# A change to a kernel

A Trainium2 kernel in raw Bass. Each change is traced through the code before it is run; then its result is given, and at the end why.

## The inputs

From the reference program:

~~~python
D_MODEL = 1024
BATCH = 1
SEQ = 256
DEPTH = 2
GRID_W = 64
ROPE_THETA = 10000.0
EPS = 1e-6
Q_BLOCK = 128
MLA_HEADS = 8
MLA_Q_LORA = 256
MLA_KV_LORA = 128
MLA_NOPE = 64
MLA_ROPE = 32
MLA_V = 64
MLA_QK = MLA_NOPE + MLA_ROPE
GQA_HEADS = 8
GQA_KV_HEADS = 2
GQA_HEAD_DIM = 64
POOL_WINDOWS = (2, 4, 8, 16)
POOL_GROUPS = 4
POOL_GROUP = 128
POOL_WIDTH = POOL_GROUPS * POOL_GROUP
N_BRANCH = 3
MLA_OUT = MLA_HEADS * MLA_V
GQA_OUT = GQA_HEADS * GQA_HEAD_DIM
D_FF = 2816
CONV_W = 3
IN_SIZES = (MLA_Q_LORA, MLA_KV_LORA, MLA_ROPE,
            GQA_HEADS * GQA_HEAD_DIM, GQA_KV_HEADS * GQA_HEAD_DIM, GQA_KV_HEADS * GQA_HEAD_DIM,
            POOL_WIDTH, N_BRANCH * D_MODEL)
IN_WIDTH = (MLA_Q_LORA + MLA_KV_LORA + MLA_ROPE
            + (GQA_HEADS + 2 * GQA_KV_HEADS) * GQA_HEAD_DIM
            + POOL_WIDTH + N_BRANCH * D_MODEL)
PLE_DIM = 256
HEAD_DIM = 64
DIFF_HEADS = 4
DSA_HEADS = 8
IDX_HEADS = 8
IDX_DIM = 64
TOPK_MAX = 256
N_GROUPS = 4
D_EXPERT = 256
def setup_inputs(seed=0):
    out = dict(first_inputs(seed))
    for name, value in second_inputs(seed + 1).items():
        if name != "x":
            out[name + "_2"] = value
    return out
def setup_inputs(seed=0):
    import zlib
    import numpy as np
    out = dict(_drawn_inputs(seed))
    spreads = {}
    factors = {'mla_q_norm_g': 2.944,
     'mla_q_head_g': 2.921,
     'mla_k_head_g': 2.713,
     'gqa_q_head_g': 3.018,
     'gqa_k_head_g': 2.96,
     'ffn_conv_b': 2.801,
     'diff_subln_g_2': 8.0,
     'ln1_g_2': 2.866,
     'ln1_b_2': 2.937,
     'b_route_group_2': 8.0,
     'b_route_expert_2': 8.0,
     'ln2_g_2': 3.539,
     'ln2_b_2': 3.038}
    for name, (base, spread) in spreads.items():
        noise = np.random.default_rng([zlib.crc32(name.encode()), seed]).standard_normal(out[name].shape)
        drawn = base * np.exp(spread * noise) if base else spread * noise
        out[name] = __import__('jax').numpy.asarray(drawn.astype(out[name].dtype))
    for name, factor in factors.items():
        out[name] = (out[name] * factor).astype(out[name].dtype)
    return out
~~~

## The kernel

This version passes the check below. Parts that the changes do not touch are left out, as marked.

~~~python
from contextlib import ExitStack
import numpy as np
import concourse.bass as bass
from concourse import mybir
F32 = mybir.dt.float32
F32R = mybir.dt.float32r
I32 = mybir.dt.int32
ACT = mybir.ActivationFunctionType
ALU = mybir.AluOpType
AX_X = mybir.AxisListType.X
P = 128
S = 256
T = S // P
D = 1024
KD = D // P
# ... lines 16 to 20 left out
GQA_H, GQA_KV, HD = 8, 2, 64
# ... lines 22 to 31 left out
DIFF_H, DSA_H, IDX_H = 4, 8, 8
# ... lines 33 to 41 left out
C_GA = C_IW + IDX_H
C_ATT = C_GA
RING = 3
CHUNK = 2048
CAP = 32
BE = P // CAP
QE = 4
QB = QE // BE
NQ = N_E // QE
KX = 512 // (QE * CAP)
NX = KD // KX
# ... lines 53 to 57 left out
FFN_TURN = (6, 2, (1, 1, 2, 2, 0, 0))
# ... lines 59 to 74 left out
class LayerSignals:
    SHARED = ("dve_chain", "hi_ready", "lo_ready", "chunk_used")
# ... lines 77 to 85 left out
class Chain:
    def __init__(self, eng, done):
        self.eng, self.done, self.n, self.i, self.per = eng, done, 0, None, 0
    def __call__(self, ins):
        self.n += 1
        ins.then_inc(self.done, 1)
        self.eng.wait_ge(self.done, later(self.n, self.i, self.per))
# ... lines 93 to 98 left out
class Lots:
    def __init__(self, order, filled, drained, before=None):
        count = list(before.count) if before else [0] * len(filled)
        self.count = count
        self.filled_s, self.drained_s, self.use = filled, drained, {}
        for name, lot in order:
            self.use[name] = (lot, count[lot])
            count[lot] += 1
    def claim(self, pe, name, i=None, per=0):
        self.wait_before(pe, name, i, per)
        return self.use[name][0]
    def filled(self, name):
        return self.filled_s[self.use[name][0]]
    def drained(self, name):
        return self.drained_s[self.use[name][0]]
    def wait_filled(self, eng, name, i=None, per=0):
        lot, n = self.use[name]
        eng.wait_ge(self.filled_s[lot], later(n + 1, i, per))
        return lot
    def wait_before(self, eng, name, i=None, per=0):
        lot, n = self.use[name]
        if n:
            eng.wait_ge(self.drained_s[lot], later(n, i, per))
    def wait_drained(self, eng, name, i=None, per=0):
        lot, n = self.use[name]
        eng.wait_ge(self.drained_s[lot], later(n + 1, i, per))
class Stream:
    def __init__(self, K, L, names, widths, ends, loads, turn, free_after, wide_from=None, fourth=None,
                 by_pool=(), before=None):
        self.K, self.L, self.names, self.width, self.ends = K, L, names, widths, ends
# ... lines 129 to 132 left out
        self.landed, self.ready, self.used, self.before = {}, {}, {}, {}
        self.raw_slot, self.raw_free = {}, {}
        slot, ready, used = (list(before.slots), before.chunks, before.uses) if before else ([0] * (RING + 1), 0, 0)
        last = [None] * RING
        wide = self.at[wide_from] if wide_from else len(names)
        for j, n in enumerate(names):
# ... lines 139 to 144 left out
            ready += 1
            self.landed[n], self.ready[n], self.before[n] = slot[raw], ready, last[r]
            self.raw_slot[n] = raw
            self.raw_free[n] = (self.ready[last[r]] if last[r] else 0) if q < RING else ready - 4
# ... lines 149 to 152 left out
        self.slots, self.chunks, self.uses = slot, ready, used
        self.ring = RING if wide_from is None else RING + 1
        self.next_hi = self.next_lo = 0
        self.by_pool = by_pool
# ... lines 157 to 165 left out
    def wait_used(self, eng, name, i=None):
        if name in self.ends:
            lot = self.L.use[self.ends[name]][0]
# ... lines 169 to 174 left out
    def split_hi(self, act, name, i=None):
        K, r, n = self.K, self.slot(name), self.columns(name)
        act.wait_ge(self.arrived(name), later(self.landed[name], i, 16 * self.turn_chunks // self.ring))
        for other in self.free_after.get(name, [self.before[name]] if self.before[name] else []):
            if other in self.at:
                self.wait_used(act, other, i)
            else:
                self.L.wait_filled(act, other, i, self.turn_lots[self.L.use[other][0]])
        act.activation(K.hi[:, r, 0:n], self.raw(name)[:, 0:n], ACT.Copy).then_inc(K.sig["hi_ready"], 1)
    def split_lo(self, dve, name, i=None):
        K, r, n = self.K, self.slot(name), self.columns(name)
        dve.wait_ge(K.sig["hi_ready"], later(self.ready[name], i, self.turn_chunks))
        dve.tensor_tensor(K.lo[:, r, 0:n], self.raw(name)[:, 0:n], K.hi[:, r, 0:n].bitcast(F32),
                          ALU.subtract).then_inc(K.sig["lo_ready"], 1)
    def hi_to(self, act, name, n=0):
        while self.next_hi <= min(self.at[name] + n, len(self.names) - 1):
            if self.names[self.next_hi]:
                self.split_hi(act, self.names[self.next_hi])
            self.next_hi += 1
    def lo_to(self, dve, name, n=0):
        while self.next_lo <= min(self.at[name] + n, len(self.names) - 1):
            chunk = self.names[self.next_lo]
            if chunk and chunk not in self.by_pool:
                self.lo_in_order(dve, chunk, self.names[self.next_lo - 1] in self.by_pool)
            self.next_lo += 1
    def lo_by_pool(self, pool):
        for chunk in self.by_pool:
            self.lo_in_order(pool, chunk, self.names[self.at[chunk] - 1] not in self.by_pool)
    def lo_in_order(self, eng, chunk, after_other):
        if after_other and self.ready[chunk] > 1:
            eng.wait_ge(self.K.sig["lo_ready"], self.ready[chunk] - 1)
        self.split_lo(eng, chunk)
    def parts(self, pe, name, i=None):
        K, r = self.K, self.slot(name)
        pe.wait_ge(K.sig["lo_ready"], later(self.ready[name], i, self.turn_chunks))
        return K.hi[:, r, :], K.lo[:, r, :]
    def done(self, last, name):
        if name not in self.ends:
            last.then_inc(self.K.sig["chunk_used"], 1)
# ... lines 214 to 234 left out
        self.ps = [ctx.enter_context(nc.psum_tensor(f"lot{n}", [P, 2, 512], F32)) for n in range(4)]
    def signals(self, sig):
        self.sig = sig
        self.landed = [sig[f"landed{r}"] for r in range(RING + 1)]
        self.filled = [sig[f"filled{n}"] for n in range(6)]
# ... lines 240 to 242 left out
        K = Layer()
        K.nc, K.A, K.ps = self.nc, self.A, self.ps
        K.raw, K.hi, K.lo, K.x, K.ident, K.stat = self.raw, self.hi, self.lo, self.x, self.ident, self.stat
        K.landed, K.filled, K.drained = self.landed, self.filled, self.drained
        K.sig = LayerSignals(self.sig, n)
# ... lines 248 to 255 left out
def token_product(K, ST, pe, out, xT, name, start, stop, k0, kn, n, tiles=range(T), c0=0, cn=None, i=None):
    w = [v[:, 0:kn * n].rearrange("p (k c) -> p k c", k=kn) for v in ST.parts(pe, name, i)]
    cn = n if cn is None else cn
    for t in tiles:
        for k in range(kn):
            last = mm3(pe, out(t), [v[:, k0 + k, t * P:(t + 1) * P] for v in xT],
                       [v[:, k, c0:c0 + cn] for v in w], start and k == 0, stop and k == kn - 1)
    return last
def project(K, L, ST, pe, name, chunks, n, xT, kn=4, turned=()):
    lot = L.claim(pe, name)
    for c, chunk in enumerate(chunks):
        for half in turned[c:c + 1] if len(chunks) > 1 else turned:
            L.wait_drained(pe, half)
        last = token_product(K, ST, pe, lambda t: K.ps[lot][:, t, 0:n], xT, chunk, c == 0, c == len(chunks) - 1,
                             c * kn, kn, n)
        ST.done(last, chunk)
    last.then_inc(L.filled(name), 1)
def transpose_x(K, L, pe, src, names, normed=None):
# ... lines 274 to 276 left out
        lot = L.claim(pe, name)
# ... lines 278 to 285 left out
def act_hi(K, L, act, name, dst, src=None):
    lot = L.wait_filled(act, name)
    act.activation(dst, flat(K.ps[lot][:, :, :]) if src is None else src(lot), ACT.Copy)\
       .then_inc(K.sig[f"hi_{name}"], 1)
def dve_lo(K, L, dve, name, dst, hi, src=None):
    lot = L.use[name][0]
# ... lines 292 to 294 left out
class Attention:
    def __init__(self, K, L, tag, units, q, k, v, scale, p, pt, mask=None, out=None, norms=None):
        self.K, self.L, self.tag, self.units = K, L, tag, units
# ... lines 298 to 313 left out
        lot = self.L.claim(pe, f"{self.tag}S{u}")
# ... lines 315 to 322 left out
        K, L, tag = self.K, self.L, self.tag
# ... lines 324 to 351 left out
        K = self.K
# ... lines 353 to 388 left out
    def seen(self, *tiles):
        if self.mask is None:
            return [[a for a in tiles]]
        return [[a[:, :, t, 0:n] for a in tiles] for t, n in enumerate(self.keys)]
# ... lines 393 to 406 left out
    def exps(self, act, u, last_turned=None):
        K, L, tag = self.K, self.L, self.tag
# ... lines 409 to 413 left out
        lot = L.use[f"{tag}S{u}"][0]
# ... lines 415 to 424 left out
        K, L, tag = self.K, self.L, self.tag
# ... lines 426 to 444 left out
        K, L, tag = self.K, self.L, self.tag
        neg = K.stat[:, 208:216].rearrange("p (b n) -> p b n", b=2)
        top = K.stat[:, 216:220]
        lot = L.wait_filled(dve, f"{tag}S{u}")
# ... lines 449 to 474 left out
        K, L, tag = self.K, self.L, self.tag
# ... lines 476 to 524 left out
def ffn_load(K, ST, sp, steps, source):
    def load(name, i=None):
        ST.may_load(sp, name, i)
        e = true_step(int(name[1:]), i)
        sp.dma_start(ST.raw(name).rearrange("p (k c) -> p k c", k=T if name[0] == "D" else KD),
# ... lines 530 to 538 left out
def ffn_pe(K, L, ST, pe, steps, xT, h):
    def hidden(e, i=None):
        lot = L.claim(pe, f"H{e}", i, 1)
        for bank, name in enumerate((f"G{e}", f"U{e}")):
            w = [v[:, 0:CHUNK].rearrange("p (k c) -> p k c", k=KD) for v in ST.parts(pe, name, i)]
            for f in range(2):
                for k in range(KD):
                    last = mm3(pe, K.ps[lot][:, bank, f * S:(f + 1) * S], [v[:, k, f * P:(f + 1) * P] for v in w],
                               [v[:, k, :] for v in xT], k == 0, k == KD - 1)
            ST.done(last, name)
# ... lines 549 to 637 left out
        last = dve.bn_stats(stats[:, t, c, :], K.x[:, t, c * 512:(c + 1) * 512])
    link(last)
def moments(K, dve, link):
    stats = K.stat[:, 176:200].rearrange("p (t c n) -> p t c n", t=T, c=2)
    both = K.stat[:, 226:230].rearrange("p (t n) -> p t n", t=T)
    for t in range(T):
        last = dve.bn_aggr(both[:, t, :], stats[:, t, :, :])
    link(last)
    return both[:, :, 0:1], both[:, :, 1:2]
# ... lines 647 to 668 left out
def moments_of(K, dve, link, t):
    both = K.stat[:, 226:230].rearrange("p (t n) -> p t n", t=T)
    link(dve.bn_aggr(both[:, t, :], K.stat[:, 176:200].rearrange("p (t c n) -> p t c n", t=T, c=2)[:, t, :, :]))
    return both[:, t, 0:1], both[:, t, 1:2]
# ... lines 673 to 687 left out
def transpose_tile(K, L, pe, src, name, t, normed):
    lot = L.claim(pe, name)
    dst = flat(K.ps[lot][:, :, :])
    for k in range(KD):
        if k % 4 == 0 and normed is not None:
            pe.wait_ge(normed, 2 * t + k // 4 + 1)
        last = pe.transpose(dst[:, k * P:(k + 1) * P], src[:, t, k * P:(k + 1) * P], K.ident[:, :])
    last.then_inc(L.filled(name), 1)
def by_feature(K, lot):
    return flat(K.ps[lot][:, :, :]).rearrange("p (k s) -> p k s", k=KD)
# ... lines 698 to 715 left out
class OneTiles:
    def __init__(self, K):
        K.base = K.floor
# ... lines 719 to 725 left out
        self.hT_hi = tile("hT_hi", [P, KD, S], F32R)
        self.hT_lo = tile("hT_lo", [P, KD, S], F32R)
# ... lines 728 to 760 left out
def block_one(K, M, layer):
    nc, A, sig, st = K.nc, K.A, K.sig, K.stat
# ... lines 763 to 773 left out
    L = Lots(order, K.filled, K.drained)
    ST = Stream(K, L, names, ONE_WIDTHS, ONE_ENDS | ffn_ends(FF_STEPS), {}, FFN_TURN, {},
                by_pool=())
    K.h = M.conv[:, 1, :, :]
    hT = (M.hT_hi, M.hT_lo)
# ... lines 779 to 827 left out
    with nc.Block() as block:
# ... lines 829 to 852 left out
        def _(pe):
            transpose_x(K, L, pe, M.tmp, ("xT0", "xT1"), sig["n1_normed"])
            project(K, L, ST, pe, "lat", ("lat0", "lat1"), LATENT, hT, turned=("xT0", "xT1"))
            project(K, L, ST, pe, "gkv", ("gkv",), 2 * GQA_KV * HD, hT, kn=KD)
            gq = L.claim(pe, "gq")
            last = token_product(K, ST, pe, lambda t: K.ps[gq][:, t, :], hT, "gq0", True, False, 0, 4, 512)
            ST.done(last, "gq0")
# ... lines 860 to 866 left out
            token_product(K, ST, pe, lambda t: K.ps[gq][:, t, :], hT, "gq1", False, True, 4, 4, 512)\
# ... lines 868 to 870 left out
            for name, chunk, n, k0, kn in (("q", "uq", MLA_H * MLA_QK, 0, 2), ("kv", "ukv", MLA_H * 2 * HD, 2, 1)):
                for t in range(T):
                    lot = L.claim(pe, f"{name}{t}")
                    for bank in range(2):
                        c0, cn = bank * 512, min(512, n - bank * 512)
                        last = token_product(K, ST, pe, lambda t: K.ps[lot][:, bank, 0:cn], cT, chunk, True, True,
                                             k0, kn, n, tiles=(t,), c0=c0, cn=cn)
                    last.then_inc(L.filled(f"{name}{t}"), 1)
            project(K, L, ST, pe, "pool", ("pool0", "pool1"), 512, hT)
# ... lines 880 to 884 left out
            project(K, L, ST, pe, "g4", ("g4a", "g4b"), 512, hT)
# ... lines 886 to 894 left out
            project(K, L, ST, pe, "g5", ("g5a", "g5b"), 512, hT)
# ... lines 896 to 903 left out
            project(K, L, ST, pe, "g2", ("g2a", "g2b"), 512, hT)
# ... lines 905 to 920 left out
            def gate_half(g, t, c):
                if c == 0:
                    L.claim(pe, f"g{g}t{t}")
                chunk = f"g{g}{'ab'[c]}"
                last = token_product(K, ST, pe, lambda t: K.ps[3][:, 1, :], hT, chunk, c == 0, c == 1,
                                     4 * c, 4, 512, tiles=(t,))
                if c == 1:
                    last.then_inc(L.filled(f"g{g}t{t}"), 1)
                elif t == 1:
                    ST.done(last, chunk)
            def branch_tile(name, t, xT):
                L.claim(pe, f"{name}t{t}")
                token_product(K, ST, pe, lambda t: K.ps[3][:, 1, :], xT, name, True, True, 0, 4, 512, tiles=(t,))\
# ... lines 934 to 937 left out
            project(K, L, ST, pe, "g3", ("g3a", "g3b"), 512, hT)
# ... lines 939 to 994 left out
            def branch_m(c, t):
                if t == 0:
                    L.claim(pe, f"bm{c}")
                token_product(K, ST, pe, lambda t: K.ps[c][:, t, :], (M.mT_hi, M.mT_lo), f"bm{c}", True, True, 0, 4, 512,
                              tiles=(t,)).then_inc(L.filled(f"bm{c}") if t else sig["bm_first"], 1)
# ... lines 1000 to 1008 left out
            def out_part(c, k, t):
                return token_product(K, ST, pe, lambda t: K.ps[(3, 0)[t]][:, c, :], hT, f"wo{c}{k}", k == 0, k == 1,
                                     4 * k, 4, 512, tiles=(t,))
# ... lines 1012 to 1021 left out
            ST.done(out_part(0, 0, 1), "wo00")
# ... lines 1023 to 1027 left out
            ST.done(out_part(1, 0, 1), "wo10")
            ST.done(out_part(0, 1, 1), "wo01")
# ... lines 1030 to 1034 left out
            ffn_pe(K, L, ST, pe, FF_STEPS, hT, (M.h_hi, M.h_lo))
        @block.scalar
        def _(act):
# ... lines 1038 to 1124 left out
            for u, after in enumerate(("bg1", "bm0", "bm1", None)):
# ... lines 1126 to 1129 left out
                if after:
                    ST.hi_to(act, after)
# ... lines 1132 to 1159 left out
            def last_step():
                e = FF_STEPS - 1
                lot = L.use[f"H{e}"][0]
# ... lines 1163 to 1179 left out
        def _(dve):
# ... lines 1181 to 1275 left out
            lot = L.use["py"][0]
# ... lines 1277 to 1377 left out
            def add_halves(t):
                lot = L.use[f"wot{t}"][0]
# ... lines 1380 to 1405 left out
            def outer_taps(e, i):
                lot = L.use[f"H{e}"][0]
# ... lines 1408 to 1422 left out
            def add(e, i, t):
                return dve.tensor_tensor(K.x[:, t, :], K.x[:, t, :],
                                         flat(K.ps[L.use[f"Y{e}t{t}"][0]][:, :, :]), ALU.add)
            def last_step():
                e = FF_STEPS - 1
                lot = L.use[f"H{e}"][0]
# ... lines 1429 to 1443 left out
                L.wait_drained(dve, f"H{e}")
                dve.wait_ge(sig["silu"], e + 1)
                dve.tensor_tensor(K.h, M.conv[:, 0, :, :], K.h, ALU.mult).then_inc(sig["h_full"], 1)
            ffn_dve(K, L, ST, dve, FF_STEPS, outer_taps, product, add, (M.h_hi, M.h_lo),
                    lambda i: link.enter(i, 2), link.leave, last_step)
# ... lines 1449 to 1455 stand in the diff
TWO_WIDTHS = {"ik": KD * (HD + IDX_H)}
TWO_ENDS = {"ik": "ik", "wo11": "wot1", "wple": "pl1",
            "bd0": "bd0t1", "bd1": "bd1", "bs0": "bs0", "bs1": "bs1"}
TWO_ENDS |= {f"{n}1": n for n in ("iq", "dq", "dk", "sq", "sk", "dv", "sv")}
TWO_ENDS |= {f"g{g}b": f"g{g}t1" for g in range(4)}
TWO_COLUMNS = {"dq": C_DQ, "dk": C_DK, "dv": C_DV, "sq": C_SQ, "sk": C_SK, "sv": C_SV, "iq": C_IQ}
class TwoTiles:
    def __init__(self, K):
        K.base = K.floor
# ... lines 1465 to 1473 left out
        self.hT_hi = tile("hT_hi", [P, KD, S], F32R)
        self.hT_lo = tile("hT_lo", [P, KD, S], F32R)
# ... lines 1476 to 1496 left out
        self.nT = over("nT", [P, KD, S], "hT_hi")
        self.y_hi = over("y_hi", [P, QB, D], "iqT", F32R)
        self.y_lo = over("y_lo", [P, QB, D], "hT_lo", F32R)
        self.xw = over("xw", [P, KD, QE * CAP], "hT_lo", off=4 * KB)
        self.xg = over("xg", [P, T, KD, P], "tmp")
# ... lines 1502 to 1516 left out
        self.w_route = tile("w_route", [P, KD, N_ROUTE])
# ... lines 1518 to 1539 left out
    nc, A, sig, st = K.nc, K.A, K.sig, K.stat
# ... lines 1541 to 1578 left out
class DiffAttention(Attention):
    def pe_turn(self, pe, u):
        K, L = self.K, self.L
        p = self.p[:, u % 2, 0:T * S].rearrange("p (t k) -> p t k", t=T)
        d = K.ps[L.use[f"{self.tag}T{u}"][0]][:, 0, :].rearrange("p (c q) -> p c q", c=T)
# ... lines 1584 to 1588 left out
        K = self.K
# ... lines 1590 to 1673 left out
class Experts:
    def __init__(self, K, M, source):
        assert QB == 1
        self.K, self.M, self.source = K, M, source
        sig = K.sig
        order = expert_lots()
        self.L = Lots(order, [sig[f"e_filled{n}"] for n in range(E_LOTS)], [sig[f"e_drained{n}"] for n in range(E_LOTS)])
# ... lines 1681 to 1693 left out
        self.parts = {"G": KD, "U": KD, "D": T, "p": 4}
# ... lines 1695 to 1706 left out
    def filled(self, eng, name, i=None):
        lot = self.L.use[name][0]
        self.L.wait_filled(eng, name, i, self.per[lot])
        return lot
    def drained(self, eng, name, i=None):
        self.L.wait_drained(eng, name, i, self.per[self.L.use[name][0]])
    def claim(self, pe, name, i=None):
        return self.L.claim(pe, name, i, self.per[self.L.use[name][0]])
# ... lines 1715 to 1738 left out
    def load_more(self, sp, name, i):
        if name in self.ends:
            lot, n = self.L.use[self.ends[name]]
# ... lines 1742 to 1754 left out
    def done(self, last, name):
        if name in self.ends:
            last.then_inc(self.L.filled(self.ends[name]), 1)
        else:
            last.then_inc(self.K.sig["e_used"], 1)
    def gather(self, pe, q, i=None):
        K, M = self.K, self.M
# ... lines 1762 to 1774 left out
        K, M = self.K, self.M
# ... lines 1776 to 1782 left out
    def hidden(self, pe, q, s, half, i=None):
        K, M = self.K, self.M
        name = f"H{q}.{s}"
        lot = self.L.use[name][0]
# ... lines 1787 to 1790 left out
        chunks = up_chunks(q, s)[half * BE:(half + 1) * BE]
        w = [self.weights(pe, chunk, i) for chunk in chunks]
        for k in range(KD):
            for j, chunk in enumerate(chunks):
                rows = slice((s * BE + j) * CAP, (s * BE + j + 1) * CAP)
                last = pe.matmul(K.ps[0][j * CAP:(j + 1) * CAP, lot, half * D_E:(half + 1) * D_E], M.xw[:, k, rows],
                                 w[j][:, k, :], start=k == 0, stop=k == KD - 1)
                if k == KD - 1:
                    self.done(last, chunk)
    def turn(self, pe, q, s, i=None):
        K, M = self.K, self.M
# ... lines 1802 to 1806 left out
    def down(self, pe, q, s, i=None, halves=(0, 1)):
        K, M = self.K, self.M
# ... lines 1809 to 1813 left out
        chunks = down_chunks(q, s)
        w = [self.weights(pe, chunk, i) for chunk in chunks]
        for n in halves:
            for f in range(2):
                for j, chunk in enumerate(chunks):
                    last = pe.matmul(K.ps[2][j * CAP:(j + 1) * CAP, n, :], M.h[:, f, j * CAP:(j + 1) * CAP],
                                     w[j][:, f, n * 512:(n + 1) * 512], start=f == 0, stop=f == 1)
                    if n == f == 1:
# ... lines 1822 to 1831 stand in the diff
        self.drained(pe, f"W{q}")
        if n == 0:
            pe.wait_ge(self.K.sig["e_half_lo"], 1)
        else:
            self.drained(pe, f"Y{q}.0")
# ... lines 1837 to 1839 left out
        K, M = self.K, self.M
        lot = self.claim(pe, name, i)
# ... lines 1842 to 1845 left out
    def second_gate(self, pe, c, t):
        K, M = self.K, self.M
        name = f"P{c}.{t}"
        lot = self.claim(pe, name)
        for k in range(KD):
            chunk = f"pg{c}{k // 4}"
            w = self.weights(pe, chunk)
            last = pe.matmul(K.ps[1][:, lot - 2, :], M.nT[:, k, t * P:(t + 1) * P], w[:, k % 4, :], start=k == 0,
                             stop=k == KD - 1)
            if t == T - 1 and k == 3:
                self.done(last, chunk)
        last.then_inc(self.L.filled(name), 1)
    def second_sigmoid(self, act, c, t):
        lot = self.filled(act, f"P{c}.{t}")
# ... lines 1860 to 1879 left out
    def deal_features(self, act, t):
        act.wait_ge(self.K.sig["n1_normed"], 2 * (t + 1))
        act.activation(self.M.xg[:, t, :, :], self.K.x[:, t, :].rearrange("p (c k) -> p k c", k=KD), ACT.Copy)\
# ... lines 1883 to 1888 left out
    def silu(self, act, q, s, i=None):
        lot = self.filled(act, f"H{q}.{s}", i)
        if i is None and (q or s):
            before = (q, s - 1) if s else (q - 1, QB - 1)
            self.drained(act, f"H{before[0]}.{before[1]}")
# ... lines 1894 to 1921 left out
        lot = self.filled(dve, name)
# ... lines 1923 to 1930 left out
        M, sig = self.M, self.K.sig
# ... lines 1932 to 1945 left out
        M, sig = self.M, self.K.sig
# ... lines 1947 to 1960 left out
    def product(self, dve, q, s, i=None):
# ... lines 1962 to 1964 left out
        if i is None and (q or s):
            before = (q, s - 1) if s else (q - 1, QB - 1)
            self.filled(dve, f"T{before[0]}.{before[1]}")
        b = q * QB + s
        lot = self.L.use[f"H{q}.{s}"][0]
# ... lines 1970 to 1986 left out
    def overflow(self, eng):
        eng.wait_ge(self.K.sig["overflow"], 1)
        return eng.value_load(self.M.over[0:1, 0:1], min_val=0, max_val=1)
def norm_dve_of(K, dve, link, tag, t, g, b, between=None):
# ... lines 1991 to 1996 left out
        last = dve.scalar_tensor_tensor(x, x, mean, g[:, h * 512:(h + 1) * 512], ALU.subtract, ALU.mult)
# ... lines 1998 to 2006 left out
def block_two(K, M, layer, before=None, out=None):
    nc, A, sig, st = K.nc, K.A, K.sig, K.stat
    order = [("xTt0", 0), ("xTt1", 1), ("iq", 2), ("ik", 3), ("dq", 0), ("dk", 1), ("sq", 2), ("iqT", 3), ("ikT", 0),
             ("sk", 1), ("I0", 2), ("I1", 3), ("I2", 2), ("I3", 3), ("dv", 0), ("dqT", 3), ("dkT", 2),
             ("sv", 1), ("skT", 3), ("sqT", 2)]
    order += Attention.lots("da", DIFF_H, then="sa", out=4) + Attention.lots("sa", DSA_H // 2, begun=True, out=4)
    order += [(f"g{g}t{t}", 5) for g in range(4) for t in range(T)] + [("bd0t0", 5), ("bd0t1", 5)]
# ... lines 2014 to 2025 stand in the diff
    over_two = lambda m: m[:, :, :].unsqueeze(1).to_broadcast([P, 2, T, S])
    da = DiffAttention(K, L, "da", DIFF_H, q=pair(M.dqT), k=pair(M.dkT),
                       v=lambda u, h, c: M.pr[:, c, C_DV + u * P:C_DV + (u + 1) * P],
                       scale=HD ** -0.5, p=M.p, pt=M.pt, mask=over_two(M.causal), out=M.ya)
    sa = Attention(K, L, "sa", DSA_H // 2, q=pair(M.sqT), k=pair(M.skT),
                   v=lambda u, h, c: M.pr[:, c, C_SV + (2 * u + h) * HD:C_SV + (2 * u + h + 1) * HD],
                   scale=HD ** -0.5, p=M.p, pt=M.pt, mask=over_two(M.bias), out=(M.sT_hi, M.sT_lo))
    def source(name):
# ... lines 2034 to 2036 left out
        if name == "ik":
# ... lines 2038 to 2057 left out
    E = Experts(K, M, expert_source)
    stage.E, stage.sig = E, sig
    def sync(sp):
        for name in TWO_CHUNKS:
            ST.may_load(sp, name)
            if before and name in first_slot:
                before.E.wait_free(sp, E_RAW[first_slot[name]])
# ... lines 2065 to 2071 stand in the diff
                                 (M.route_b[:, 0:N_G], A["b_route_group_2"][layer]),
                                 (M.route_b[:, N_G:N_ROUTE], A["b_route_expert_2"][layer])):
                    sp.dma_start(dst, src.partition_broadcast(P)).then_inc(sig["rows"], 16)
                for c0, c1, w in ((0, N_G, "w_route_group_2"), (N_G, N_ROUTE, "w_route_expert_2")):
                    sp.dma_start(M.w_route[:, :, c0:c1], A[w][layer].rearrange("(k p) c -> p k c", p=P))\
# ... lines 2077 to 2081 left out
            if before and name == "bd0":
# ... lines 2083 to 2103 left out
        for j, chunk in ((8, "wo01"), (0, "wo11")):
            sp.wait_ge(sig["lo_ready"], ST.ready[chunk])
# ... lines 2106 to 2109 left out
        sp.wait_ge(sig["lo_ready"], ST.ready["wple"])
        E.load(sp, E.names[10], E.expert(E.names[10]))
        for j, chunk in ((15, "wo11"), (13, "wple")):
            ST.wait_used(sp, chunk)
# ... lines 2114 to 2121 left out
        more = E.overflow(sp)
# ... lines 2123 to 2134 left out
    def tensor(pe):
        def both(*names):
            for n in names:
                L.wait_drained(pe, n)
        def group(name):
            project(K, L, ST, pe, name, (f"{name}0", f"{name}1"), 512, hT)
        def turn(name, src, pairs):
            lot = L.claim(pe, name)
            d = flat(K.ps[lot][:, :, :]).rearrange("p (k s) -> p k s", k=4)
            for k in range(pairs):
# ... lines 2145 to 2171 stand in the diff
        pe.wait_ge(sig["index_ready"], 1)
        turn("iqT", M.pr[:, :, C_IQ:C_IK], 4)
        turn("ikT", M.ik2[:, :, :], 1)
        group("sk")
        both("iqT", "ikT")
# ... lines 2177 to 2193 left out
        both("dqT", "dkT", "dv")
        def gate_half(g, t, c):
            if c == 0:
                L.claim(pe, f"g{g}t{t}")
            chunk = f"g{g}{'ab'[c]}"
            last = token_product(K, ST, pe, lambda t: K.ps[3][:, 1, :], hT, chunk, c == 0, c == 1,
                                 4 * c, 4, 512, tiles=(t,))
            if c == 1:
                last.then_inc(L.filled(f"g{g}t{t}"), 1)
            elif t == 1:
                ST.done(last, chunk)
        def branch_first(t):
            L.claim(pe, f"bd0t{t}")
            token_product(K, ST, pe, lambda t: K.ps[3][:, 1, :], (M.yT_hi, M.yT_lo), "bd0", True, True, 0, 4, 512,
                          tiles=(t,)).then_inc(L.filled(f"bd0t{t}"), 1)
        da.scores(pe, 0)
        da.scores(pe, 1)
        both("skT")
# ... lines 2212 to 2214 left out
        both("sqT", "sv")
# ... lines 2216 to 2250 left out
        both("yT")
# ... lines 2252 to 2255 left out
        lot = L.claim(pe, "bd1")
        token_product(K, ST, pe, lambda t: K.ps[2][:, t, :], (M.yT_hi, M.yT_lo), "bd1", True, True, 0, 4, 512)\
            .then_inc(L.filled("bd1"), 1)
        def branch_s(c, t):
            lot = L.use[f"bs{c}"][0]
            if t == 0:
                L.claim(pe, f"bs{c}")
            token_product(K, ST, pe, lambda t: K.ps[lot][:, t, :], (M.sT_hi, M.sT_lo), f"bs{c}", True, True, 0, 4, 512,
                          tiles=(t,)).then_inc(L.filled(f"bs{c}") if t else sig["bs_first"], 1)
# ... lines 2265 to 2273 left out
        def out_part(c, k, t):
            return token_product(K, ST, pe, lambda t: K.ps[(2, 1)[t]][:, c, :], hT, f"wo{c}{k}", k == 0, k == 1,
                                 4 * k, 4, 512, tiles=(t,))
        both("saO3")
# ... lines 2278 to 2280 left out
        both("bd0t1")
        turn_merged(0)
        if before:
# ... lines 2284 to 2287 left out
        both("mT0")
        out_part(0, 0, 0)
        ST.done(out_part(0, 0, 1), "wo00")
# ... lines 2291 to 2294 left out
        both("mT1")
        out_part(0, 1, 0)
        out_part(1, 1, 0).then_inc(L.filled("wot0"), 1)
        ST.done(out_part(1, 0, 1), "wo10")
        ST.done(out_part(0, 1, 1), "wo01")
        transpose_tile(K, L, pe, K.x, "nTt0", 0, sig["n1_normed"])
        out_part(1, 1, 1).then_inc(L.filled("wot1"), 1)
        def second_products(c):
            lot = L.claim(pe, f"pl{c}")
            token_product(K, ST, pe, lambda t: K.ps[lot][:, t, :], (M.pT_hi, M.pT_lo), "wple", True, True,
                          0, 2, D, c0=c * 512, cn=512).then_inc(L.filled(f"pl{c}"), 1)
        def route_tile(t):
            lot = L.use["rt"][0]
# ... lines 2308 to 2312 left out
            both(f"nTt{t}")
            for k in range(KD):
                last = pe.matmul(K.ps[lot][:, t, 0:N_ROUTE], M.nT[:, k, t * P:(t + 1) * P], M.w_route[:, k, :],
                                 start=k == 0, stop=k == KD - 1)
# ... lines 2317 to 2319 left out
        both("pT")
# ... lines 2321 to 2327 left out
        out = K.ps[L.use["rank"][0]]
# ... lines 2329 to 2332 left out
        both("rt")
        E.gather(pe, 0)
        both("rank")
        L.claim(pe, "count")
        out = K.ps[L.use["count"][0]]
        pe.matmul(out[:, 1, 0:N_E], ones, M.r32_r[:, 0, :], start=True, stop=False)
        pe.matmul(out[:, 1, 0:N_E], ones, M.r32_r[:, 1, :], start=False, stop=True).then_inc(L.filled("count"), 1)
        both("pl0")
# ... lines 2341 to 2344 left out
            E.gather(pe, 1)
        both("count")
        for q in range(NQ - 1):
            E.hidden(pe, q + 1, 0, 0)
            E.turn(pe, q, 0)
# ... lines 2350 to 2355 stand in the diff
                E.gather(pe, q + 2)
            E.turn_rows(pe, q + 1)
            for c in range(2):
                if PLE_AT.get(c) == q:
                    E.second_gate(pe, c, 0)
                    E.second_gate(pe, c, 1)
            if q == 0:
# ... lines 2363 to 2371 stand in the diff
        E.give_half(pe, NQ - 1, 1)
        with pe.If(more_rounds > 0):
            with pe.Fori(0, (S // CAP - 1) * NQ) as i:
                E.gather(pe, NQ, i)
                E.turn_rows(pe, NQ, i)
# ... lines 2377 to 2381 left out
                E.give(pe, NQ, i)
    def first_hi(act, name):
        if before:
            for slot in E_SPLIT[first_slot[name]]:
                before.E.wait_free(act, slot)
        ST.hi_to(act, name)
    def tile_hi(act, t):
        act_hi(K, L, act, f"xTt{t}", M.hT_hi[:, :, t * P:(t + 1) * P], lambda lot: by_feature(K, lot))
    def tile_lo(dve, t):
        dve_lo(K, L, dve, f"xTt{t}", M.hT_lo[:, :, t * P:(t + 1) * P], M.hT_hi[:, :, t * P:(t + 1) * P],
               lambda lot: by_feature(K, lot))
    def scalar(act):
# ... lines 2394 to 2397 left out
        def whole(ps):
            return ps[:, :, :]
        def columns(name):
            ST.hi_to(act, f"{name}1", 2)
            c = TWO_COLUMNS[name]
# ... lines 2403 to 2413 stand in the diff
        act.activation(st[:, 122:124], st[:, 122:124], ACT.Exp).then_inc(sig["lam_exps"], 1)
        columns("dq")
        columns("dk")
        columns("sq")
        take("iqT", flat(M.iqT[:, :, :]))
# ... lines 2419 to 2476 left out
        if before:
# ... lines 2478 to 2493 left out
        def half_turned(t):
            lot = L.wait_filled(act, f"nTt{t}")
            n = (KD, 4)[t]
# ... lines 2497 to 2508 left out
        take("pl1", M.pl[:, 1, :, :], whole)
        E.act_pieces(act, 0)
        E.silu(act, 0, 0)
        if QB == 1:
            E.act_pieces(act, 1)
# ... lines 2514 to 2519 stand in the diff
                E.act_pieces(act, q + 2)
            for c in range(2):
                if PLE_AT.get(c) == q:
                    E.second_sigmoid(act, c, 0)
# ... lines 2524 to 2530 stand in the diff
        with act.If(more_rounds > 0):
            with act.Fori(0, (S // CAP - 1) * NQ) as i:
                E.act_pieces(act, NQ, i)
                for s in range(QB):
                    E.silu(act, NQ, s, i)
# ... lines 2536 to 2546 stand in the diff
        def tt(out, a, b, op):
            return dve.tensor_tensor(out, a, b, op)
        def take(name, dst, part=None):
            lot = L.wait_filled(dve, name)
            dve.tensor_copy(dst, flat(K.ps[lot][:, :, :]) if part is None else part(K.ps[lot]))\
               .then_inc(L.drained(name), 1)
# ... lines 2553 to 2564 stand in the diff
        lam = M.lam[:, 0:4 * HD].rearrange("p (a b d) -> p a b d", a=2, b=2)
        prod = M.scratch[:, 0:2 * HD].rearrange("p (a d) -> p a d", a=2)
        link(tt(prod, lam[:, :, 0, :], lam[:, :, 1, :], ALU.mult))
        dve.tensor_reduce(st[:, 122:124], prod, AX_X, ALU.add).then_inc(sig["lam_dots"], 1)
        L.wait_drained(dve, "iq")
        L.wait_drained(dve, "ik")
# ... lines 2571 to 2573 left out
        dve.tensor_scalar(M.wi[:, :, :], M.pr[:, :, C_IW:C_GA], IDX_H ** -0.5, None, ALU.mult)\
           .then_inc(sig["index_ready"], 1)
        ST.lo_to(dve, "dq1", 1)
# ... lines 2577 to 2580 left out
        ST.lo_to(dve, "dk1", 2)
# ... lines 2582 to 2586 left out
        ST.lo_to(dve, "sq1", 2)
        take("ikT", M.ikT[:, :], lambda ps: ps[:, 0, 0:S])
        ST.lo_to(dve, "sk1", 2)
# ... lines 2590 to 2626 left out
        rounds(0, 7, {1: ("sv1", 0), 3: ("g0a", 0), 5: ("g0b", 0)})
# ... lines 2628 to 2674 left out
        if before:
# ... lines 2676 to 2689 left out
        lot = L.wait_filled(dve, "bd1")
# ... lines 2691 to 2693 left out
        def merge_s(c, t):
            lot = L.use[f"bs{c}"][0]
# ... lines 2696 to 2721 left out
        lot = L.wait_filled(dve, "wot0")
# ... lines 2723 to 2728 left out
        lot = L.use["wot1"][0]
# ... lines 2730 to 2738 left out
        lot = L.wait_filled(dve, "nTt1")
        dve.tensor_copy(M.nT[:, 4:8, P:S], by_feature(K, lot)[:, 4:8, :]).then_inc(L.drained("nTt1"), 1)
        lot = L.wait_filled(dve, "rt")
# ... lines 2742 to 2780 left out
        lot = L.wait_filled(dve, "rank")
# ... lines 2782 to 2795 left out
        lot = L.wait_filled(dve, "count")
# ... lines 2797 to 2800 left out
        dve.tensor_copy(M.over[:, 0:1], st[:, 164:165]).then_inc(sig["overflow"], 1)
# ... lines 2802 to 2805 left out
        for q in range(NQ - 1):
            if q < NQ - 2:
                E.rows(dve, q + 2)
            if q:
                E.adds(dve, q - 1)
                E.back(dve, q)
# ... lines 2812 to 2817 stand in the diff
                E.weigh_rows(dve, q + 2)
            E.product(dve, q + 1, 0)
            if q < NQ - 2:
                E.out_lo(dve, q, 0)
            for c in range(2):
# ... lines 2823 to 2829 stand in the diff
        E.half_lo(dve, NQ - 1, 0)
        E.add_half(dve, NQ - 1, 0, 0)
        E.add_half(dve, NQ - 1, 1, 0)
        stats_of(K, dve, 0, 0)
        link(stats_of(K, dve, 1, 0))
# ... lines 2835 to 2838 left out
        with dve.If(more_rounds > 0):
# ... lines 2840 to 2848 left out
                E.adds(dve, NQ, i)
            E.added(dve, NQ, (S // CAP - 1) * NQ - 1)
            for t in range(T):
                stats_of(K, dve, t, 0)
                last = stats_of(K, dve, t, 1)
# ... lines 2854 to 2859 stand in the diff
        ST.lo_by_pool(pool)
# ... lines 2861 to 2867 stand in the diff
    return stage
INS = ["x", "attn_norm_g", "w_in", "mla_q_norm_g", "mla_w_uq", "mla_kv_norm_g", "mla_w_ukv", "mla_q_head_g",
       "mla_k_head_g", "gqa_q_head_g", "gqa_k_head_g", "pool_w", "pool_scale", "w_branch_mla", "w_branch_gqa",
       "w_branch_pool", "w_out", "ffn_norm_g", "ffn_w_up", "ffn_conv_w", "ffn_conv_b", "ffn_w_down", "p_2",
       "positions_2", "w_in_2", "diff_lambda_2", "diff_subln_g_2", "w_branch_diff_2", "w_branch_dsa_2", "w_out_2",
# ... lines 2873 to 2902 left out
def build(nc, A, out):
    with ExitStack() as ctx:
        K = Core(nc, ctx, A)
# ... lines 2906 to 2926 left out
        layer0.after = layer1
# ... lines 2928 to 2960 left out
~~~

## The check

Each version is built for the chip and then run in the instruction-level simulator with its race detector on. The run must end, and the outputs must be finite and agree with the reference within bounds. A version can fail by a data race, a semaphore race, a deadlock, NaN or inf, wrong values, a read of memory that it has not written, or a refusal by the build. The simulator fills memory that was never written with NaN and refuses most reads of bytes that still belong to an earlier tile.

## Change 1, to the kernel above

~~~diff
--- before.py
+++ after.py
@@ -1449,7 +1449,7 @@
         @block.gpsimd
         def _(pool):
             ST.lo_by_pool(pool)
-TWO_CHUNKS = ["iq0", "iq1", "ik", "dq0", "dq1", "dk0", "dk1", "sq0", "sq1", "sk0", "sk1", "dv0", "dv1", "sv0", "sv1",
+TWO_CHUNKS = ["ik", "iq0", "iq1", "dq0", "dq1", "dk0", "dk1", "sq0", "sq1", "sk0", "sk1", "dv0", "dv1", "sv0", "sv1",
               "g0a", "g0b", "g1a", "g1b", "g2a", "g2b", "g3a", "g3b", "bd0", "bd1", "bs0", "bs1",
               "wo00", "wo10", "wo01", "wo11", "wple"]
 N_ROUTE = N_G + N_E
@@ -1822,10 +1822,10 @@
                         self.done(last, chunk)
         if halves == (0,):
             last.then_inc(K.sig["e_half"], 1)
-    def give(self, pe, q, i=None):
+    def give(self, pe, q, i=None, tiles=range(T)):
         self.drained(pe, f"W{q}", i)
         self.drained(pe, f"Y{q}.0", i)
-        for t in range(T):
+        for t in tiles:
             for n in range(2):
                 self.give_part(pe, f"B{q}.{2 * t + n}", t, n, i)
     def give_half(self, pe, q, n):
@@ -2014,12 +2014,12 @@
     order += [("yT", 0), ("bs0", 1), ("bs1", 0), ("bd1", 2), ("mT0", 3), ("wot0", 2), ("wot1", 1), ("mT1", 0),
               ("pT", 3), ("nTt0", 0), ("pl0", 3), ("pl1", 2), ("nTt1", 0), ("rt", 1), ("rank", 0), ("count", 0)]
     L = Lots(order, K.filled, K.drained, before and before.L)
-    ST = Stream(K, L, TWO_CHUNKS, TWO_WIDTHS, TWO_ENDS, {}, FFN_TURN, {}, by_pool=("iq0",) if before else (),
+    ST = Stream(K, L, TWO_CHUNKS, TWO_WIDTHS, TWO_ENDS, {}, FFN_TURN, {}, by_pool=(),
                 before=before and before.ST)
     stage = Layer()
     stage.L, stage.ST, stage.after = L, ST, None
     x_normed = before and before.sig["n2_normed"]
-    first_slot = {"iq0": 0, "iq1": 1, "ik": 2}
+    first_slot = {"ik": 0, "iq0": 1, "iq1": 2}
     hT = (M.hT_hi, M.hT_lo)
     merged = M.tmp
     pair = lambda tile: lambda u, h: tile[h * HD:(h + 1) * HD, u, :]
@@ -2065,7 +2065,7 @@
             dst = ST.raw(name)[:, 0:ST.columns(name)]
             src = source(name)
             sp.dma_start(dst.rearrange("p (k c) -> p k c", k=src.shape[1]), src).then_inc(ST.arrived(name), 16)
-            if name == "ik":
+            if name == "iq1":
                 for dst, src in ((M.lam[:, 0:4 * HD], A["diff_lambda_2"][layer].rearrange("a d -> (a d)")),
                                  (M.lam[:, 4 * HD:4 * HD + 2], A["c_lam_init"][layer]),
                                  (M.sub[:, :], A["diff_subln_g_2"][layer]),
@@ -2145,27 +2145,27 @@
                 for t in range(T):
                     last = pe.transpose(d[:, k, t * P:(t + 1) * P], src[:, t, k * P:(k + 1) * P], K.ident[:, :])
             last.then_inc(L.filled(name), 1)
-        for t in range(T):
-            transpose_tile(K, L, pe, K.x, f"xTt{t}", t, x_normed)
-        def first_part(c, t):
-            lot = L.use["iq"][0]
-            both(f"xTt{t}")
-            last = token_product(K, ST, pe, lambda t: K.ps[lot][:, t, 0:512], hT, f"iq{c}", c == 0, c == 1, 4 * c, 4, 512,
-                                 tiles=(t,))
+        def first_part(name, t, c=0, chunks=1):
+            lot, n = L.use[name][0], 512 if chunks > 1 else HD + IDX_H
+            chunk = f"{name}{c}" if chunks > 1 else name
+            last = token_product(K, ST, pe, lambda t: K.ps[lot][:, t, 0:n], hT, chunk, c == 0, c == chunks - 1,
+                                 4 * c, KD // chunks, n, tiles=(t,))
             if t == 1:
-                ST.done(last, f"iq{c}")
-                if c == 1:
-                    last.then_inc(L.filled("iq"), 1)
+                ST.done(last, chunk)
+                if c == chunks - 1:
+                    last.then_inc(L.filled(name), 1)
+        transpose_tile(K, L, pe, K.x, "xTt0", 0, x_normed)
+        L.claim(pe, "ik")
         L.claim(pe, "iq")
-        first_part(0, 0)
-        if before:
-            first_part(1, 0)
-            first_part(0, 1)
-        else:
-            first_part(0, 1)
-            first_part(1, 0)
-        first_part(1, 1)
-        project(K, L, ST, pe, "ik", ("ik",), HD + IDX_H, hT, kn=KD)
+        both("xTt0")
+        first_part("ik", 0)
+        transpose_tile(K, L, pe, K.x, "xTt1", 1, x_normed)
+        first_part("iq", 0, 0, 2)
+        both("xTt1")
+        first_part("ik", 1)
+        first_part("iq", 1, 0, 2)
+        first_part("iq", 0, 1, 2)
+        first_part("iq", 1, 1, 2)
         group("dq")
         group("dk")
         group("sq")
@@ -2350,6 +2350,7 @@
             if q:
                 E.give(pe, q - 1)
             if q == NQ - 2:
+                more_rounds = E.overflow(pe)
                 E.down(pe, q, 0)
             E.hidden(pe, q + 1, 0, 1)
             if q < NQ - 2:
@@ -2363,9 +2364,9 @@
                 both("pl1")
             if q < NQ - 2:
                 E.down(pe, q, 0)
-        more_rounds = E.overflow(pe)
-        E.give(pe, NQ - 2)
+        E.give(pe, NQ - 2, tiles=(0,))
         E.turn(pe, NQ - 1, 0)
+        E.give(pe, NQ - 2, tiles=(1,))
         E.down(pe, NQ - 1, 0, halves=(0,))
         E.give_half(pe, NQ - 1, 0)
         E.down(pe, NQ - 1, 0, halves=(1,))
@@ -2403,11 +2404,9 @@
             take(name, M.pr[:, :, c:c + 512], whole)
         if before is None:
             tile_hi(act, 0)
-            tile_hi(act, 1)
-            ST.hi_to(act, "iq0", 1)
-        else:
-            tile_hi(act, 1)
-        first_hi(act, "ik")
+            ST.hi_to(act, "iq0")
+        tile_hi(act, 1)
+        first_hi(act, "iq1")
         columns("iq")
         ST.hi_to(act, "ik", 2)
         act.wait_ge(sig["lam_dots"], 1)
@@ -2514,6 +2513,7 @@
         for q in range(NQ - 1):
             E.turned(act, q, 0)
             if q == NQ - 2:
+                more_rounds = E.overflow(act)
                 E.out_hi(act, q, 0)
             E.silu(act, q + 1, 0)
             if q < NQ - 2:
@@ -2524,7 +2524,6 @@
                     E.second_sigmoid(act, c, 1)
             if q < NQ - 2:
                 E.out_hi(act, q, 0)
-        more_rounds = E.overflow(act)
         E.turned(act, NQ - 1, 0)
         E.half_hi(act, NQ - 1, 0)
         E.half_hi(act, NQ - 1, 1)
@@ -2536,11 +2535,11 @@
                     E.turned(act, NQ, s, i)
                     E.out_hi(act, NQ, s, i)
         if stage.after:
-            stage.after.first_hi(act, "iq0")
+            stage.after.first_hi(act, "ik")
         act.activation(st[:, 232:233], K.ident[:, 0:1], ACT.Sqrt)
         root_act_of(K, act, "n2", 0)
         if stage.after:
-            stage.after.first_hi(act, "iq1")
+            stage.after.first_hi(act, "iq0")
             stage.after.tile_hi(act, 0)
         root_act_of(K, act, "n2", 1)
     def vector(dve, link):
@@ -2553,12 +2552,9 @@
         cos, sin = M.rot[:, :, 0:8], M.rot[:, :, 8:16]
         if before is None:
             tile_lo(dve, 0)
-            tile_lo(dve, 1)
-        else:
-            ST.lo_to(dve, "iq1")
-            tile_lo(dve, 1)
-        ST.lo_to(dve, "iq0", 2)
-        ST.lo_to(dve, "iq1", 2)
+        ST.lo_to(dve, "iq0")
+        tile_lo(dve, 1)
+        ST.lo_to(dve, "iq1", 1)
         ST.lo_to(dve, "ik", 2)
         take("ik", M.pr[:, :, C_IK:C_GA], lambda ps: ps[:, :, 0:HD + IDX_H])
         dve.wait_ge(sig["rows"], 80)
@@ -2812,6 +2808,7 @@
             if q < NQ - 2:
                 E.dve_pieces(dve, q + 2)
             else:
+                more_rounds = E.overflow(dve)
                 E.out_lo(dve, q, 0)
             E.row_weights(dve, q + 1)
             if q < NQ - 2:
@@ -2823,7 +2820,6 @@
                 if PLE_AT.get(c) == q:
                     E.added(dve, q - 1)
                     E.second_add(dve, link, c)
-        more_rounds = E.overflow(dve)
         E.adds(dve, NQ - 2)
         E.back(dve, NQ - 1)
         E.added(dve, NQ - 2)
@@ -2854,6 +2850,8 @@
             last.then_inc(sig["over_stats"], 1)
             dve.wait_ge(sig["over_stats"], 1)
         norm_dve_of(K, dve, link, "n2", 0, M.ln_g, M.ln_b)
+        if stage.after:
+            stage.after.ST.lo_to(dve, "ik")
         link(stats_of(K, dve, 1, 1))
         norm_dve_of(K, dve, link, "n2", 1, M.ln_g, M.ln_b, stage.after and (lambda dve: stage.after.tile_lo(dve, 0)))
     def gpsimd(pool):
@@ -2861,7 +2859,7 @@
         if before:
             L.wait_filled(pool, "iq")
             L.wait_drained(pool, "xTt1")
-            pool.wait_ge(sig["hi_ready"], ST.ready["ik"])
+            pool.wait_ge(sig["hi_ready"], ST.ready["iq1"])
             pool.sem_clear(K.sig.experts()).then_inc(sig["e_clear"], 1)
     stage.first_hi, stage.tile_hi, stage.tile_lo = first_hi, tile_hi, tile_lo
     stage.sync, stage.tensor, stage.scalar, stage.vector, stage.gpsimd = sync, tensor, scalar, vector, gpsimd
~~~

### Trace

1. The diff, in order.
- `TWO_CHUNKS`: `ik` moves to position 0, `iq0` to 1, `iq1` to 2. Positions from `dq0` (3) on are unchanged.
- `give` gains `tiles`.
- `by_pool` becomes empty and `first_slot` follows the new positions.
- The small-row loads (`rows`, 16 each) follow `iq1` instead of `ik`.
- PE start: `ik` (ps[3]) and `iq` (ps[2]) are computed per tile, with `xTt1` transposed between.
- `E.overflow` moves into the last trip of the `q` loop on PE, ACT and DVE. The last full `give` is split around `turn`.
- ACT and DVE starts are reordered. The end of the previous layer now splits `ik` and `iq0` on ACT, and the low half of `ik` on DVE.
- Pool waits on `ST.ready["iq1"]` before `sem_clear`.

2. Do ring counts still match? Ring rows: ik 0, iq0 1, iq1 2, dq0 0, dq1 1, dk0 2. `ready` counts by position: 1, 2, 3, 4, 5, 6 above the base. `iq0` is the only one of the first three outside `TWO_ENDS`, so it alone gives `chunk_used`. PE calls `ST.done` on `iq0` in `first_part("iq", 1, 0, 2)`, ahead of any later chunk. `ik` ends in `filled("ik")` and `iq1` in `filled("iq")`, each once, at t=1 and c=chunks-1. The counts agree.

3. Shapes of `first_part`. For `ik`: chunks=1, n=64+8=72, 8 k-steps, 576 columns = `TWO_WIDTHS["ik"]`; start and stop are both true. For `iq`: n=512, four k-steps, c=0 starts and c=1 stops. Tile t lands in bank t of its lot. Between iq0 t0 and iq1 t0 the writes go to ps[3], ps[1] (`xTt1`) and ps[2] bank 1. By the Trainium skill's PSUM page a starting matmul clears bits in its own 2 KiB bank only, so no open sum is cleared.

4. First block-two layer (`before` is None). PE: xTt0, wait drained xTt0, ik t0, xTt1, iq0 t0. ACT: hi xTt0, hi ik, hi iq0, hi xTt1. DVE: lo xTt0, lo ik, lo iq0, lo xTt1, lo iq1, lo dq0. PE's ik t0 needs lo ik, which needs hi ik, and neither needs xTt1. ACT waits on xTt1 only after hi iq0. The iq0 t0 product needs lo iq0, issued on DVE before `tile_lo(1)`. No cycle.

5. Does DVE's `lo_to("iq1", 1)` hang on dq0? It waits for four hi splits. ACT runs `first_hi("iq1")`, then `columns("iq")`, whose `hi_to("iq1", 2)` covers positions 3 and 4. dq0 waits for `filled("ik")`, given by ik t1, which needs only lo xTt1; that is already issued on DVE. dq1 waits for iq0's use, given by iq0 t1. `take("iq")` follows and needs lo iq1, issued before lo dq0. Closed.

6. `lo_to("ik", 2)` now reaches position 2 and does nothing, so lo dq1 moves to `ST.lo_to(dve, "dq1", 1)`. Before that DVE waits for `iq` drained (ACT, independent of lo dq1) and `ik` drained (its own take). ACT waits for `lam_dots`, issued earlier on DVE. PE holds in group dq until lo dq1 arrives, and nothing printed makes the index work need lo dq1. Lines 2571 to 2573 are left out.

7. Second layer, at the seam. ACT in the previous layer: `first_hi("ik")`, root of tile 0, `first_hi("iq0")`, `tile_hi(0)`, root of tile 1. DVE: norm tile 0, lo ik, stats, norm tile 1 with `tile_lo(0)` inside. The lo ik waits for a hi split that ACT issues before the root that norm tile 0 already needed. `tile_hi(0)` needs xTt0, which needs only tile 0 normed. PE ik t0 then needs lo ik and lo xTt0, both available before tile 1 is done; xTt1 is transposed after. No cycle.

8. Does DVE overwrite a lo row still read as an expert weight? `first_hi` runs `before.E.wait_free(act, slot)` for every slot in `E_SPLIT[first_slot[name]]`, before the split that raises `hi_ready`; `split_lo` waits for that value. The mapping is by physical position, so row 0 keeps its guard. Raw rows keep theirs through `E_RAW[first_slot[name]]` on SP. The old Pool write of lo row 0 relied on the same chain. With `by_pool` empty, `lo_in_order` gets no cross-engine case, so all `lo_ready` increments come from DVE.

9. Does ik t0 write ps[3] before the experts' PSUM reads are over? Formerly those products followed both transposes and thus normed ≥ 4. Now they follow `xTt0`, whose waits run to normed 2, and its drain. Tile 0's normalization on DVE stands after the overflow block and its `E.adds`. Final halves of both tiles stand in or before left-out lines 2835 to 2838; x halves beyond that are not added after the norm, only `stats_of(K, dve, 1, 1)`, which reads `K.x`. So DVE's reads of expert sums precede normed on that engine, which the skill states is strict FIFO, and for T and W in ps[3] PE itself waits until they are drained. The earlier transpose into ps[0] depended on the same order.

10. The `sem_clear`. Pool waits for `filled("iq")`, now the last of PE's opening products, drained xTt1, and the third hi split. SP's expert waits precede the third landing; ACT's precede the third split. DVE's lo ik waits only on `hi_ready`, not on a cleared semaphore. The clear remains behind every expert wait.

11. Small rows. They are issued after the third load, the same position and the same free wait as before. `rows` totals are unchanged, and DVE still waits for 80.

12. The overflow read. DVE writes `M.over` and raises `overflow` before its `q` loop; each `E.overflow` keeps `wait_ge(overflow, 1)`. The q == NQ-2 trip is the last one of `range(NQ - 1)`, so `more_rounds` is bound on all three engines. Reading earlier shortens the time the bytes must live.

13. The split `give`. PE: B6.0, B6.1 (for NQ=8), turn 7, B6.2, B6.3. Turn 7 needs `product(7)` and silu, both issued before DVE's `adds(NQ - 2)`. DVE then takes B6.0 and B6.1 and waits for B6.2, which follows turn 7; turn 7 needs the previous T emptied by `turned` in the loop. A hang would need T7 to share a lot with B6.0 or B6.1. `second_gate` places lots 2 and 3 in ps[1], H in ps[0], Y in ps[2]; `expert_lots` is left out, so T's own lot is not printed. The repeated waits on W and Y are for values already reached.

14. The riskiest new access is the DVE write of lo row 0 in the previous layer; the `wait_free` inside `first_hi`, followed by `hi_ready`, orders it. The remaining doubt is the left-out lot table behind turn 7. Nothing printed fails, so the forecast is a pass.

Verdict before the run: it passes the check (chance of passing: 86 in 100).

### Result

The version passed the check. It also gave the right result on a Trainium2 chip.

## Why change 1 passed

A near version deadlocked:

~~~text
DeadlockException: Deadlock detected!
simulate(): machine quiescent with 52 timeline(s) still parked — deadlock:
  core 0 I-10439: parked on SemWait { wait: SyncWait { sync_type: semaphore, id: 156, ant_name: Some("hi_xTt1_0"), wait_mode: sem_ge_imm, wait_value: Some(1), wait_reg: None }, receive_overhead_ns: 7 }
  core 0 I-12171: parked on SemWait { wait: SyncWait { sync_type: semaphore, id: 177, ant_name: Some("filled2"), wait_mode: sem_ge_imm, wait_value: Some(18), wait_reg: None }, receive_overhead_ns: 8 }
[cut]
~~~

From that version to this one:

~~~diff
--- before.py
+++ after.py
@@ -2405,8 +2405,6 @@
         if before is None:
             tile_hi(act, 0)
-            tile_hi(act, 1)
             ST.hi_to(act, "iq0")
-        else:
-            tile_hi(act, 1)
+        tile_hi(act, 1)
         first_hi(act, "iq1")
         columns("iq")
@@ -2555,8 +2553,6 @@
         if before is None:
             tile_lo(dve, 0)
-            tile_lo(dve, 1)
-        else:
-            ST.lo_to(dve, "iq0")
-            tile_lo(dve, 1)
+        ST.lo_to(dve, "iq0")
+        tile_lo(dve, 1)
         ST.lo_to(dve, "iq1", 1)
         ST.lo_to(dve, "ik", 2)
~~~

The easiest place to break was the start of the first layer (`before is None`). PE now issues xTt0, `first_part("ik", 0)`, and only then the xTt1 transpose. That product waits on `lo_ready` for `ik`, which needs `hi_ready` from ACT. So neither ACT nor DVE may wait for xTt1 before splitting `ik`. The lines that keep this are `ST.hi_to(act, "iq0")` ahead of `tile_hi(act, 1)`, and `ST.lo_to(dve, "iq0")` ahead of `tile_lo(dve, 1)`.

In the near version `tile_hi(act, 1)` stood before the split, so ACT waited for xTt1 while PE waited for `ik`. DVE's `tile_lo(dve, 1)`, ahead of lo `ik`, closes a second loop on its own. The message's `hi_xTt1_0` >= 1 is likely that DVE wait in the first layer. `filled2` >= 18 is likely a follower, a later wait on lot 2 such as Pool's `L.wait_filled(pool, "iq")` in the next layer.

In the old kernel PE transposed both tiles before any product, so the same ACT and DVE order was harmless there. The rule comes from the code: each engine waits in its own program order. This version also gave the right result on the chip.

The trace in hindsight. Step 4 decided it, by placing hi and lo of `ik` and `iq0` before tile 1 on ACT and DVE.

Step 3 is false where it says that between iq0 t0 and iq1 t0 the writes include "ps[1] (`xTt1`)". That transpose precedes iq0 t0; between the two come ik t1 in ps[3] bank 1 and iq0 t1 in ps[2] bank 1. Its conclusion stands.

Step 13's "for NQ=8" is a guess, since `N_E` is not printed, and T's lot is left out. Steps 6, 8 and 9 also lean on left-out lines. The result settles those doubts for the run. Step 14 calls the seam write riskiest, while the near version failed at the order of step 4.

To carry over. When a change puts a product between two transposes on PE, check on each engine that splits that product's weights that the split is issued before any wait for the later transpose, separately for the first layer and the following one.
